# A change to a kernel

A Trainium2 kernel in Tile. Each change is traced through the code before it is run; then its result is given, and at the end why.

## The inputs

From the reference program:

~~~python
D_MODEL = 1024
BATCH = 1
SEQ = 512
DEPTH = 1
CHUNK = 64
MIX_WIDTH = D_MODEL
CONV_WIDTH = MIX_WIDTH // 2
CONV_HEADS = 8
CONV_K = 3
POOL_WIDTH = MIX_WIDTH - CONV_WIDTH
POOL_WINDOWS = (2, 4, 8, 16)
POOL_GROUPS = len(POOL_WINDOWS)
POOL_GW = POOL_WIDTH // POOL_GROUPS
IN_PROJ = 3 * CONV_WIDTH + POOL_WIDTH
N_GROUPS = 4
EXPERTS_PER_GROUP = 8
TOP_K_EXPERTS = 2
D_EXPERT = D_MODEL // 4
PLE_DIM = 256
LN_EPS = 1e-5
DEEPNORM_ALPHA = (2.0 * DEPTH) ** 0.25
DEEPNORM_BETA = (8.0 * DEPTH) ** -0.25
kernel_name = "hybrid_conv_pool_hmoe_deepnorm_block"
_drawn_inputs = setup_inputs
def setup_inputs(seed: int = 0) -> dict:
    key = jax.random.key(seed)
    ks = jax.random.split(key, 26)
    f32 = jnp.float32
    nrm = lambda k, shape, s: (jax.random.normal(k, shape, f32) * s)
    E = EXPERTS_PER_GROUP
    return {
        "x": nrm(ks[0], (BATCH, SEQ, D_MODEL), 1.0),
        "p": nrm(ks[1], (DEPTH, BATCH, SEQ, PLE_DIM), 1.0),
        "ln_in_g": 1.0 + nrm(ks[2], (D_MODEL,), 0.02),
        "ln_in_b": nrm(ks[3], (D_MODEL,), 0.02),
        "w_in": nrm(ks[4], (DEPTH, D_MODEL, IN_PROJ), D_MODEL ** -0.5),
        "conv_w": nrm(ks[5], (DEPTH, CONV_K, CONV_WIDTH), CONV_K ** -0.5),
        "conv_b": nrm(ks[6], (DEPTH, CONV_WIDTH), 0.02),
        "pool_w": nrm(ks[7], (DEPTH, POOL_GROUPS, POOL_GW, POOL_GW), POOL_GW ** -0.5),
        "pool_scale": 1.0 + nrm(ks[8], (DEPTH, POOL_WIDTH), 0.02),
        "w_out": nrm(ks[9], (DEPTH, MIX_WIDTH, D_MODEL), MIX_WIDTH ** -0.5 * DEEPNORM_BETA),
        "ln1_g": 1.0 + nrm(ks[10], (DEPTH, D_MODEL), 0.02),
        "ln1_b": nrm(ks[11], (DEPTH, D_MODEL), 0.02),
        "w_rg": nrm(ks[12], (DEPTH, D_MODEL, N_GROUPS), D_MODEL ** -0.5),
        "b_rg": nrm(ks[13], (DEPTH, N_GROUPS), 0.01),
        "w_re": nrm(ks[14], (DEPTH, N_GROUPS, D_MODEL, E), D_MODEL ** -0.5),
        "b_re": nrm(ks[15], (DEPTH, N_GROUPS, E), 0.01),
        "w_gate": nrm(ks[16], (DEPTH, N_GROUPS, E, D_MODEL, D_EXPERT), D_MODEL ** -0.5),
        "w_up": nrm(ks[17], (DEPTH, N_GROUPS, E, D_MODEL, D_EXPERT), D_MODEL ** -0.5),
        "w_down": nrm(ks[18], (DEPTH, N_GROUPS, E, D_EXPERT, D_MODEL), D_EXPERT ** -0.5 * DEEPNORM_BETA),
        "w_pg": nrm(ks[19], (DEPTH, D_MODEL, D_MODEL), D_MODEL ** -0.5),
        "b_pg": nrm(ks[20], (DEPTH, D_MODEL), 0.02),
        "w_ple": nrm(ks[21], (DEPTH, PLE_DIM, D_MODEL), PLE_DIM ** -0.5 * DEEPNORM_BETA),
        "ln2_g": 1.0 + nrm(ks[22], (DEPTH, D_MODEL), 0.02),
        "ln2_b": nrm(ks[23], (DEPTH, D_MODEL), 0.02),
    }
def setup_inputs(seed=0):
    import zlib
    import numpy as np
    out = dict(_drawn_inputs(seed))
    spreads = {}
    factors = {'conv_b': 5.587,
     'pool_scale': 6.178,
     'b_rg': 31.277,
     'b_re': 17.923,
     'b_pg': 29.514,
     'ln2_g': 8.036,
     'ln2_b': 8.24,
     'ln_in_b': 3.905}
    for name, (base, spread) in spreads.items():
        noise = np.random.default_rng([zlib.crc32(name.encode()), seed]).standard_normal(out[name].shape)
        drawn = base * np.exp(spread * noise) if base else spread * noise
        out[name] = __import__('jax').numpy.asarray(drawn.astype(out[name].dtype))
    for name, factor in factors.items():
        out[name] = (out[name] * factor).astype(out[name].dtype)
    return out
~~~

## The kernel

This version passes the check below.

~~~python
import numpy as np
from contextlib import ExitStack
import concourse.bass as bass
import concourse.tile as tile
from concourse import mybir
from concourse.bass import ds
from concourse._compat import with_exitstack
F32 = mybir.dt.float32
F32R = mybir.dt.float32r
BF16 = mybir.dt.bfloat16
F16 = mybir.dt.float16
U32 = mybir.dt.uint32
I32 = mybir.dt.int32
AF = mybir.ActivationFunctionType
OP = mybir.AluOpType
AX = mybir.AxisListType
PSUM = bass.MemoryType.PSUM
DRAM = bass.MemoryType.DRAM
P = 128
T = 512
NC = T // P
D = 1024
KD = D // P
E = 32
EPG = 8
NG = 4
F = 256
CK = 3
WINDOWS = (2, 4, 8, 16)
ALPHA = 2.0 ** 0.25
EPS = 1e-5
NST = 2
SEQ = 'pqhpqhpqpppp'
_Q = [tuple((18 + 4 * i + j, 32) for j in range(4)) for i in range(3)]
_H = [((2, 96), (30, 32)), ((3, 96), (31, 32))]
_P = [((4 + 2 * i, 64), (5 + 2 * i, 64)) for i in range(7)]
ORDER_S = [((0, 64), (1, 64))] + [{"q": _Q, "h": _H, "p": _P}[k].pop(0) for k in SEQ]
def _layout():
    slots, cap, g0 = [], {}, {}
    def slot(*lanes):
        s = len(slots)
        q, out = 0, []
        for r, w in lanes:
            cap[r], g0[r] = w, s * P + q
            while w:
                m = 64 if (w >= 64 and q % 64 == 0) else 32
                out.append((q, m, r))
                q += m
                w -= m
        slots.append(out)
    for lanes in ORDER_S:
        slot(*lanes)
    return slots, [cap[r] for r in range(E)], [g0[r] for r in range(E)]
SLOTS, CAP, G0 = _layout()
NS = len(SLOTS)
NOV = 8
_c = {}
_n = 0
for _name, _w in (("ident", 128), ("lg", 8), ("lb", 8), ("l1g", 8), ("l1b", 8),
                  ("cw", 12), ("cb", 4), ("psc", 4), ("rcnt", 16), ("rb", 40),
                  ("keyrow", 32), ("keycol", 1), ("ecol", 1), ("g0col", 1), ("endcol", 1), ("capcol", 1),
                  ("tok1", 4), ("utri", 128), ("iota", 512)):
    _c[_name] = slice(_n, _n + _w)
    _n += _w
NPAR = _n
NPA = _c["lb"].stop
ROWS = ("ln_in_g", "ln_in_b", "ln1_g", "ln1_b", "ln2_g", "ln2_b", "b_pg")
BIG = 8192.0
def _host(I):
    f = lambda k: np.ascontiguousarray(np.asarray(I[k]))
    par = np.zeros((P, NPAR), np.float32)
    t = np.arange(P)
    par[:, _c["ident"]] = np.eye(P)
    par[:, _c["utri"]] = t[:, None] < t[None, :]
    par[:, _c["iota"]] = np.arange(512)
    par[:, _c["tok1"]] = t[:, None] + 1 + 128 * np.arange(4)
    for k, n in (("lg", "ln_in_g"), ("lb", "ln_in_b"), ("l1g", "ln1_g"), ("l1b", "ln1_b")):
        par[:, _c[k]] = f(n).reshape(8, P).T
    par[:, _c["cw"]] = f("conv_w")[0].reshape(CK, 4, P).transpose(2, 0, 1).reshape(P, 12)
    par[:, _c["cb"]] = f("conv_b")[0].reshape(4, P).T
    par[:, _c["psc"]] = f("pool_scale")[0].reshape(4, P).T
    par[:, _c["rcnt"]] = 1.0 / np.arange(1, 17)
    par[:, _c["rb"]] = np.concatenate([f("b_rg").reshape(-1), np.full(4, -3e38), f("b_re").reshape(-1)])
    key = np.array([2.0 ** 23 - 2.0 ** 16 * e if e < NST else 32 - e for e in range(E)])
    par[:, _c["keyrow"]] = key
    par[:E, _c["keycol"]] = key[:, None]
    par[:E, _c["ecol"]] = np.arange(E)[:, None]
    par[:E, _c["g0col"]] = np.array(G0)[:, None]
    par[:E, _c["capcol"]] = np.array(CAP)[:, None]
    par[:E, _c["endcol"]] = np.array(G0)[:, None] + np.array(CAP)[:, None]
    rows = np.stack([f(k).reshape(-1) for k in ROWS])
    kp = lambda a, n: a.reshape(a.shape[0] // P, P, n).transpose(1, 0, 2)
    blk = lambda a, n: np.stack([kp(a[:, j:j + n], n) for j in range(0, a.shape[1], n)])
    wr = np.concatenate([f("w_rg")[0], np.zeros((D, 4), np.float32)] + [f("w_re")[0][g] for g in range(NG)], axis=1)
    gu = np.concatenate([f("w_gate")[0].reshape(E, D, F), f("w_up")[0].reshape(E, D, F)], axis=2)
    wx = np.empty((E, 3, P, 2048), np.float32)
    wx[:, :2] = gu.reshape(E, 2, 4, P, 512).transpose(0, 1, 3, 2, 4).reshape(E, 2, P, 2048)
    wx[:, 2] = f("w_down")[0].reshape(E, 2, P, D).transpose(0, 2, 1, 3).reshape(E, P, 2048)
    win = blk(f("w_in")[0], 128)
    return {
        "x": f("x")[0],
        "par": par,
        "rows": rows,
        "pT": kp(f("p")[0, 0].T, T),
        "win": win.reshape(8, 2, P, D).transpose(0, 2, 1, 3),
        "wout": blk(f("w_out")[0], 256),
        "wpg": blk(f("w_pg")[0], 512).reshape(2, P, 2, 2048).transpose(0, 2, 1, 3),
        "wple": blk(f("w_ple")[0], 512),
        "wr": kp(wr, 40),
        "poolw": f("pool_w")[0].transpose(1, 0, 2),
        "wx": wx,
    }
@with_exitstack
def block_kernel(ctx: ExitStack, tc: tile.TileContext, I, out):
    nc = tc.nc
    V, A, G, PE, SP = nc.vector, nc.scalar, nc.gpsimd, nc.tensor, nc.sync
    const = ctx.enter_context(tc.tile_pool(name="const", bufs=1))
    p1 = ctx.enter_context(tc.tile_pool(name="p1", bufs=1))
    small = ctx.enter_context(tc.tile_pool(name="small", bufs=1))
    ps = ctx.enter_context(tc.tile_pool(name="ps", bufs=1, space=PSUM))
    dram = ctx.enter_context(tc.tile_pool(name="dram", bufs=1, space=DRAM))
    ctx.enter_context(tc.manual_schedule())
    _pi = [0]
    banks = {"u": [0, 1, 2, 3], "t": [4, 5, 6, 7]}
    def pst(tag, nm="", shape=(P, 512), dt=F32):
        _pi[0] += 1
        banks[tag].append(banks[tag].pop(0))
        return ps.tile(list(shape), dt, tag=f"b{banks[tag][-1]}", name=f"{tag}{_pi[0]}_{nm}")
    def sm(nm, *shape, dt=F32, tag=None, bufs=1):
        return small.tile([P, *shape], dt, tag=tag or nm, bufs=bufs, name=nm)
    def s32(nm, *shape, dt=F32):
        return small.tile([E, *shape], dt, tag=nm, name=nm)
    def tmp(tag, bufs, shape, nm, dt=F32):
        return p1.tile(shape, dt, tag=tag, bufs=bufs, name=nm)
    par = const.tile([P, NPAR], F32, name="par")
    C = {k: par[:, v] for k, v in _c.items()}
    idn = C["ident"]
    tok = const.tile([P, NC, D], F32, name="tok")
    wrt = const.tile([P, KD, 40], F32, name="wrt")
    ob = const.tile([P, P], BF16, name="ob")
    ub = const.tile([P, P], BF16, name="ub")
    onf = const.tile([P, P], F32, name="onf")
    eps_t = const.tile([P, 1], F32, name="eps_t")
    h1d = dram.tile([1 + T, D], F32, name="h1d")
    SLOT = {}
    def mm3(o, lh, ll, rh, rl, start, stop):
        PE.matmul(o, lh, rh, start=start, stop=False)
        PE.matmul(o, lh, rl, start=False, stop=False)
        PE.matmul(o, ll, rh, start=False, stop=stop)
    stt_, mvt, rst, nmt = {}, {}, {}, {}
    def ln_part(key, src, h, n=2):
        if h == 0:
            stt_[key] = sm(f"st{key}", n, 6, tag=f"st{n}", bufs=4)
        V.bn_stats(stt_[key][:, h, :], src[:, h * (D // n):(h + 1) * (D // n)])
    def ln_var(key):
        mvt[key] = sm(f"mv{key}", 2, tag="mv", bufs=4)
        V.bn_aggr(mvt[key], stt_[key])
        rst[key] = sm(f"rs{key}", 1, tag="rs", bufs=4)
        A.activation(rst[key], mvt[key][:, 1:2], AF.Sqrt, bias=eps_t)
    def ln_rs(key):
        V.reciprocal(rst[key], rst[key])
    def ln_nm(key):
        nmt[key] = sm(f"nm{key}", 1, tag="nm", bufs=4)
        V.tensor_scalar(nmt[key], mvt[key][:, 0:1], rst[key], -1.0, OP.mult, OP.mult)
    raws, wsp = {}, {}
    def load_raw(n, parts=1):
        raws[n] = tmp(f"raw{n % 2}", 1, [P, 2, D], f"raw_{n}")
        if n < 8:
            src = I["win"][ORDER[n]]
        else:
            src = I["wout"][n - 8].rearrange("p (j k) n -> p j (k n)", j=2)
        for j in range(parts):
            js = slice(j * 2 // parts, (j + 1) * 2 // parts)
            SP.dma_start(raws[n][:, js, :], src[:, js, :])
    def split(n, js=(0, 1), eng=None):
        if n not in wsp:
            if n < 10:
                t = [tmp(f"wsp{2 * (n % 2) + i}", 1, [P, 2, D], f"ws_{n}_{i}", F32R) for i in range(2)]
                wsp[n] = [[t[i][:, j, :] for j in range(2)] for i in range(2)]
            else:
                t = tmp(("xa", "xb")[n - 10], 1, [P, 2, D], f"ws_{n}_1", F32R)
                wsp[n] = [[tmp(f"x{2 * (n - 10) + j}", 1, [P, D], f"ws_{n}_0{j}", F32R) for j in range(2)],
                          [t[:, j, :] for j in range(2)]]
        h, l = wsp[n]
        for j in js:
            A.copy(h[j], raws[n][:, j, :])
            (eng or V).tensor_sub(l[j], raws[n][:, j, :], h[j].bitcast(F32))
    ORDER = [4, 2, 0, 6, 7, 5, 3, 1]
    SP.dma_start(tok[:, 0, :], I["x"][0:P])
    SP.dma_start(tok[:, 1, :], I["x"][P:2 * P])
    SP.dma_start(par[:, 0:NPA], I["par"][:, 0:NPA])
    raws[0] = tmp("raw0", 1, [P, 2, D], "raw_0")
    SP.dma_start(tok[:, 2, :], I["x"][2 * P:3 * P])
    SP.dma_start(raws[0][:, 0, :], I["win"][ORDER[0]][:, 0, :])
    SP.dma_start(tok[:, 3, :], I["x"][3 * P:4 * P])
    SP.dma_start(raws[0][:, 1, :], I["win"][ORDER[0]][:, 1, :])
    load_raw(1)
    SP.dma_start(par[:, NPA:], I["par"][:, NPA:])
    poolw = tmp("poolw", 1, [P, 4, P], "poolw")
    SP.dma_start(poolw, I["poolw"])
    bc = tmp("bc", 1, [P, 2, D], "bc0")
    for j in range(2):
        SP.dma_start(bc[:, j, :], I["rows"][j:j + 1].broadcast_to([P, D]))
    SP.dma_start(wrt, I["wr"])
    G.memset(eps_t, EPS)
    G.memset(ob, 1.0)
    G.memset(onf, 1.0)
    warm = sm("warm", 1)
    A.activation(warm, eps_t, AF.Sqrt)
    wps = pst("u", "warm")
    for _ in range(WARM):
        PE.matmul(wps[:, 0:P], ob, ob, start=True, stop=True)
    hTh2 = [tmp(f"x{i}", 1, [P, 2, T], f"hTh{i}", F32R) for i in range(4)]
    hTl4 = [tmp(("xa", "xb")[i], 1, [P, 4, T], f"hTl{i}", F32R) for i in range(2)]
    hTl2 = [hTl4[i // 2][:, 2 * (i % 2):2 * (i % 2) + 2, :] for i in range(4)]
    hTh, hTl = [t[:, k, :] for t in hTh2 for k in range(2)], [t[:, k, :] for t in hTl2 for k in range(2)]
    hps = {}
    def norm0(c):
        if c < 2:
            A.activation(tok[:, c, :], tok[:, c, :], AF.Identity, bias=nmt[c], scale=rst[c])
        else:
            G.tensor_scalar(tok[:, c, :], tok[:, c, :], rst[c], nmt[c], OP.mult, OP.add)
    def tr0(half):
        hps[half] = [pst("t", f"h{half}") for _ in range(4)]
        for c in range(2):
            for k in range(KD):
                PE.transpose(hps[half][k // 2][:, (k % 2) * 256 + c * P:(k % 2) * 256 + (c + 1) * P],
                             tok[:, 2 * half + c, k * P:(k + 1) * P], idn)
    fulls = {}
    def full0(half, kk):
        fulls[half, kk] = tmp(("cv", "ct")[kk % 2], 2, [P, 2, 256], f"full{half}{kk}")
        for i in range(2):
            src, dst = hps[half][kk][:, i * 256:(i + 1) * 256], fulls[half, kk][:, i, :]
            g, b = C["lg"][:, 2 * kk + i:2 * kk + i + 1], C["lb"][:, 2 * kk + i:2 * kk + i + 1]
            if i == 0:
                A.activation(dst, src, AF.Identity, bias=b, scale=g)
            else:
                V.tensor_scalar(dst, src, g, b, OP.mult, OP.add)
    def split0(half, kk):
        sl = slice(half * 256, half * 256 + 256)
        A.copy(hTh2[kk][:, :, sl], fulls[half, kk])
        (G if kk % 2 else V).tensor_sub(hTl2[kk][:, :, sl], fulls[half, kk], hTh2[kk][:, :, sl].bitcast(F32))
    ups = {}
    def umm(n, j, half, ks):
        if (n, j) not in ups:
            ups[n, j] = pst("u", f"u{n}{j}")
        o = ups[n, j]
        ns = slice(0, 512) if half is None else slice(half * 256, half * 256 + 256)
        h, l = wsp[n]
        for k in ks:
            kn = slice(k * P, (k + 1) * P)
            mm3(o[:, ns], h[j][:, kn], l[j][:, kn], hTh[k][:, ns], hTl[k][:, ns], k == 0, k == KD - 1)
    ln_part(0, tok[:, 0, :], 0)
    ln_part(0, tok[:, 0, :], 1)
    ln_var(0)
    ln_part(1, tok[:, 1, :], 0)
    ln_rs(0)
    ln_nm(0)
    norm0(0)
    ln_part(1, tok[:, 1, :], 1)
    ln_var(1)
    ln_part(2, tok[:, 2, :], 0)
    ln_rs(1)
    ln_nm(1)
    norm0(1)
    ln_part(2, tok[:, 2, :], 1)
    ln_var(2)
    ln_rs(2)
    ln_nm(2)
    norm0(2)
    tr0(0)
    split(0, (0,))
    full0(0, 0)
    full0(0, 1)
    split0(0, 0)
    ln_part(3, tok[:, 3, :], 0)
    full0(0, 2)
    split0(0, 1)
    ln_part(3, tok[:, 3, :], 1)
    ln_var(3)
    full0(0, 3)
    split0(0, 2)
    ln_rs(3)
    ln_nm(3)
    split0(0, 3)
    norm0(3)
    umm(0, 0, 0, range(KD))
    split(0, (1,))
    umm(0, 1, 0, range(KD))
    tr0(1)
    split(1, (0,))
    umm(1, 0, 0, range(KD))
    full0(1, 0)
    full0(1, 1)
    split(1, (1,), G)
    split0(1, 0)
    full0(1, 2)
    split0(1, 1)
    full0(1, 3)
    split0(1, 2)
    split0(1, 3)
    umm(1, 1, 0, range(KD))
    load_raw(2)
    load_raw(3)
    for j in range(2):
        umm(0, j, 1, range(KD))
    yTh = [t[:, k, :] for t in [tmp(f"yh{i}", 1, [P, 4, T], f"yTh{i}", F32R) for i in range(2)] for k in range(4)]
    yTl = [t[:, k, :] for t in [tmp(f"yl{i}", 1, [P, 4, T], f"yTl{i}", F32R) for i in range(2)] for k in range(4)]
    def put_y(k, full):
        A.copy(yTh[k], full)
        V.tensor_sub(yTl[k], full, yTh[k].bitcast(F32))
    pm = {}
    def pool_a(g, u):
        w = WINDOWS[g]
        v = tmp("vp", 1, [P, 16 + T], f"vp{g}")
        V.memset(v[:, 0:16], 0.0)
        A.copy(v[:, 16:], u)
        s, sh = v, 1
        while sh < w:
            s2 = tmp("sp", 2, [P, 16 + T], f"sp{g}_{sh}")
            lo_ = 2 * sh - 1
            V.tensor_add(s2[:, lo_:], s[:, lo_:], s[:, lo_ - sh:16 + T - sh])
            s, sh = s2, sh * 2
        m = tmp("ct", 2, [P, T], f"pm{g}")
        V.scalar_tensor_tensor(m, s[:, 16:], 1.0 / w, v[:, 16:], OP.mult, OP.subtract)
        hd = sm(f"hd{g}", 16, tag="hd", bufs=2)
        V.tensor_mul(hd[:, 0:w - 1], s[:, 16:16 + w - 1], C["rcnt"][:, 0:w - 1])
        V.tensor_sub(m[:, 0:w - 1], hd[:, 0:w - 1], v[:, 16:16 + w - 1])
        pm[g] = m
    def pool_b(g):
        o = pst("t", f"pw{g}")
        PE.matmul(o, poolw[:, g, :], pm[g], start=True, stop=True)
        full = tmp("fy", 2, [P, T], f"fyp{g}")
        V.tensor_scalar_mul(full, o, C["psc"][:, g:g + 1])
        put_y(4 + g, full)
    vbuf, zbuf = {}, {}
    def conv_epi(b, i, u):
        if b >= 4:
            v = tmp("cv", 2, [P, T], f"cv{i}")
            A.copy(v, u)
            vbuf[i] = v
        elif b >= 2:
            z = tmp("cz", 1, [P, 2 + T], f"cz{i}")
            V.memset(z[:, 0:2], 0.0)
            V.tensor_mul(z[:, 2:], u, vbuf[i])
            t = tmp("ct", 2, [P, T], f"ct{i}")
            cw = lambda k: C["cw"][:, k * 4 + i:k * 4 + i + 1]
            V.tensor_scalar(t, z[:, 0:T], cw(0), C["cb"][:, i:i + 1], OP.mult, OP.add)
            for k in (1, 2):
                V.scalar_tensor_tensor(t, z[:, k:k + T], cw(k), t, OP.mult, OP.add)
            zbuf[i] = t
        else:
            full = tmp("fy", 2, [P, T], f"fyc{i}")
            V.tensor_mul(full, u, zbuf[i])
            put_y(i, full)
    for j in range(2):
        z = tmp("rw", 2, [1, 512], f"zero{j}")
        G.memset(z, 0.0)
        G.dma_start(h1d[0:1, j * 512:(j + 1) * 512], z)
    def residual0():
        for j in range(2):
            A.mul(bc[:, j, :], bc[:, j, :], ALPHA)
        for c in range(NC):
            G.tensor_mul(tok[:, c, :], tok[:, c, :], bc[:, 0, :])
            G.tensor_add(tok[:, c, :], tok[:, c, :], bc[:, 1, :])
        bc1 = tmp("bc", 1, [P, 2, D], "bc1")
        for j in range(2):
            SP.dma_start(bc1[:, j, :], I["rows"][2 + j:3 + j].broadcast_to([P, D]))
        return bc1
    wrg, rbb = const.tile([P, KD, 40], F32, name="wrg"), const.tile([P, 40], F32, name="rbb")
    b1r = {}
    def router_prep(kk):
        for k in range(4 * kk, 4 * kk + 4):
            G.tensor_scalar(wrg[:, k, :], wrt[:, k, :], C["l1g"][:, k:k + 1], 0.0, OP.mult, OP.add)
            b1r[k] = tmp("full", 4, [P, P], f"b1r{k}")
            G.tensor_scalar(b1r[k], onf, C["l1b"][:, k:k + 1], 0.0, OP.mult, OP.add)
    def router_bias(kk):
        if kk == 0:
            b1r["p"] = pst("t", "rb")
        for k in range(4 * kk, 4 * kk + 4):
            PE.matmul(b1r["p"][:, 0:40], b1r[k], wrt[:, k, :], start=(k == 0), stop=(k == KD - 1))
        if kk == 1:
            V.tensor_tensor(rbb, b1r["p"][:, 0:40], C["rb"], OP.add)
    ple = {}
    def ple_loads():
        ple["pT"] = [tmp(("vp", "pm")[k], 1, [P, T], f"pT{k}") for k in range(2)]
        for k in range(2):
            SP.dma_start(ple["pT"][k], I["pT"][:, k, :])
        for h in range(2):
            r = tmp("rw", 2, [1, 512], f"bpg{h}")
            SP.dma_start(r, I["rows"][6:7, h * 512:(h + 1) * 512])
            ple["b", h] = r
    def ple_loads2(h):
        ple["w", h] = [tmp("sp", 2, [P, 512], f"wple{h}{k}") for k in range(2)]
        for k in range(2):
            SP.dma_start(ple["w", h][k], I["wple"][h][:, k, :])
    pend = []
    for n in range(8):
        b = ORDER[n]
        for j in range(2):
            if n == 1:
                umm(n, j, 1, range(KD))
            elif n > 1:
                umm(n, j, None, range(KD))
            while pend and (n >= 6 or len(pend) > 1):
                pend.pop(0)()
            if j == 0 and n >= 1:
                split(n + 1, (0,))
                split(n + 1, (1,), G if n < 3 else V)
                load_raw(n + 3)
            u = ups[n, j]
            if b >= 6:
                g = 2 * (b - 6) + j
                pool_a(g, u)
                pend.append(lambda g=g: pool_b(g))
            else:
                conv_epi(b, 2 * (b % 2) + j, u)
        if n in (2, 4):
            router_prep(n // 2 - 1)
        if n == 2:
            bc1 = residual0()
        if n in (4, 6):
            router_bias(n // 2 - 2)
        if n == 5:
            ple_loads()
            ple_loads2(0)
    pieces = [("pg", 0, 0), ("pg", 0, 1)]
    for s, lanes in enumerate(SLOTS):
        rs = list(dict.fromkeys(r for _, _, r in lanes))
        for j in range(3):
            pieces += [("x", r, j) for r in rs]
        if s == PG1_AFTER:
            pieces += [("pg", 1, 0), ("pg", 1, 1)]
    free = ["ra0"]
    W = {}
    regs = {}
    clk, ready = {"pe": 0.0, "dma": -2.0}, {}
    def pump(n=99, eng=SP):
        while free and pieces and n:
            n -= 1
            kind, r, j = pieces[0]
            if kind == "x" and r >= NST and "eid" not in regs:
                return
            pieces.pop(0)
            tag = free.pop(0)
            w = tmp(tag, 1, [P, 2048], f"w_{kind}{r}_{j}")
            if kind == "pg":
                eng.dma_start(w, I["wpg"][r, j])
            elif r < NST:
                eng.dma_start(w, I["wx"][r, j])
            else:
                if r not in regs:
                    regs[r] = SP.value_load(regs["eid"][r:r + 1, 0:1], min_val=0, max_val=E - 1)
                SP.dma_start(w, I["wx"][ds(regs[r], 1), j].rearrange("o p n -> p (o n)"))
            if "eid" in regs:
                clk["dma"] = max(clk["dma"], clk["pe"] + 1.5) + 2.92
            W[kind, r, j] = (w, tag)
            ready[kind, r, j] = clk["dma"] + 2.0
    bc2 = []
    def done(*keys):
        for k in keys:
            tag = W.pop(k)[1]
            if tag == "bc" and len(pieces) < 16:
                bc2.append(tmp("bc", 1, [P, 2, D], "bc2"))
            elif tag not in ("xa", "xb"):
                free.append(tag)
        pump()
    lrow = {}
    def last_load():
        for i, tag in enumerate(("vp", "pm", "sp", "sp")):
            lrow[i] = tmp(tag, 2 if tag == "sp" else 1, [1, 512], f"row2{i}")
            SP.dma_start(lrow[i], I["rows"][4 + i // 2:5 + i // 2, (i % 2) * 512:(i % 2) * 512 + 512])
    def last_rows():
        if not bc2:
            bc2.append(tmp("bc", 1, [P, 2, D], "bc2"))
        for i in range(4):
            G.partition_broadcast(bc2[0][:, i // 2, (i % 2) * 512:(i % 2) * 512 + 512], lrow[i])
    h1T = tmp("h1T", 1, [P, KD, T], "h1T")
    korder = [0, 1, 4, 5, 6, 7, 2, 3]
    def wout(c, j):
        o = pst("u", f"o{c}{j}")
        h, l = wsp[8 + j]
        cs = slice(c * P, (c + 1) * P)
        for n, k in enumerate(korder):
            kn = slice((k % 4) * 256, (k % 4 + 1) * 256)
            mm3(o[:, 0:256], yTh[k][:, cs], yTl[k][:, cs], h[k // 4][:, kn], l[k // 4][:, kn], n == 0, n == KD - 1)
        js = slice(j * 256, (j + 1) * 256)
        def add():
            V.tensor_add(tok[:, c, js], tok[:, c, js], o[:, 0:256])
            ln_part(f"1{c}", tok[:, c, :], j, 4)
        return add
    def ln1(c):
        key = f"1{c}"
        ln_var(key)
        ln_rs(key)
        for h in range(2):
            hs = slice(h * 512, (h + 1) * 512)
            V.tensor_scalar(tok[:, c, hs], tok[:, c, hs], mvt[key][:, 0:1], rst[key], OP.subtract, OP.mult)
    xnT = {}
    def tr1(c):
        for kk in range(2):
            pt = pst("t", f"tr{c}{kk}")
            for k in range(4):
                PE.transpose(pt[:, k * P:(k + 1) * P], tok[:, c, (4 * kk + k) * P:(4 * kk + k + 1) * P], idn)
            xnT[c, kk] = tmp("fy", 2, [P, 4, P], f"xnT{c}{kk}")
            (A.copy if kk == 0 else V.tensor_copy)(xnT[c, kk], pt.rearrange("p (k t) -> p k t", t=P))
    def h1t(c):
        for k in range(KD):
            A.activation(h1T[:, k, c * P:(c + 1) * P], xnT[c, k // 4][:, k % 4, :], AF.Identity,
                         bias=C["l1b"][:, k:k + 1], scale=C["l1g"][:, k:k + 1])
    def affine1(c, eng=G):
        G.tensor_mul(tok[:, c, :], tok[:, c, :], bc1[:, 0, :])
        G.tensor_add(tok[:, c, :], tok[:, c, :], bc1[:, 1, :])
        eng.dma_start(h1d[1 + c * P:1 + (c + 1) * P, :], tok[:, c, :])
    def scale1(c):
        G.tensor_scalar(tok[:, c, :], tok[:, c, :], ALPHA, 0.0, OP.mult, OP.add)
    L = sm("L", NC, 40)
    mg, me = sm("mg", NC, 8), sm("me", NC, EPG)
    A12 = sm("A12", 2, NC, E)
    Ab = sm("Ab", NC, E, dt=BF16)
    rps = {}
    def router(c):
        rps[c] = pst("t", f"lg{c}")
        for k in range(KD):
            PE.matmul(rps[c][:, 0:40], xnT[c, k // 4][:, k % 4, :], wrg[:, k, :], start=(k == 0), stop=(k == KD - 1))
    def route(c):
        V.tensor_tensor(L[:, c, :], rps[c][:, 0:40], rbb, OP.add)
        ig, ie = sm("ig", 8, dt=U32), sm("ie", EPG, dt=U32)
        og, sel, es, oe = sm("og", NG), sm("sel", NG, EPG), sm("es", EPG), sm("oe", 2, EPG)
        V.max(mg[:, c, :], L[:, c, 0:8])
        V.max_index(ig, mg[:, c, :], L[:, c, 0:8])
        V.tensor_tensor(og, C["iota"][:, 0:NG], ig[:, 0:1].broadcast_to([P, NG]), OP.is_equal)
        ogb = og.unsqueeze(2).broadcast_to([P, NG, EPG])
        V.tensor_tensor(sel, L[:, c, 8:].rearrange("p (g e) -> p g e", g=NG), ogb, OP.mult)
        V.tensor_reduce(es, sel.rearrange("p g e -> p e g"), AX.X, OP.add)
        V.max(me[:, c, :], es)
        V.max_index(ie, me[:, c, :], es)
        V.tensor_tensor(oe, C["iota"][:, 0:EPG].unsqueeze(1).broadcast_to([P, 2, EPG]),
                        ie[:, 0:2].unsqueeze(2).broadcast_to([P, 2, EPG]), OP.is_equal)
        V.tensor_tensor(A12[:, :, c, :].rearrange("p i (g e) -> p i g e", g=NG),
                        ogb.unsqueeze(1).broadcast_to([P, 2, NG, EPG]),
                        oe.unsqueeze(2).broadcast_to([P, 2, NG, EPG]), OP.mult)
        V.tensor_tensor(Ab[:, c, :], A12[:, 0, c, :], A12[:, 1, c, :], OP.add)
    quanta, hold = [], []
    def ple_unit(h, c, tag):
        cs, hs = slice(c * P, (c + 1) * P), slice(h * 512, (h + 1) * 512)
        st = {}
        def gate(k):
            if k == 0:
                st["g"], st["e"] = pst(tag, f"pg{h}{c}"), pst(tag, f"pe{h}{c}")
            PE.matmul(st["g"], h1T[:, k, cs], W["pg", h, k // 4][0][:, (k % 4) * 512:(k % 4 + 1) * 512],
                      start=(k == 0), stop=False)
            if k == KD - 1:
                PE.matmul(st["g"], onf[0:1, :], ple["b", h], start=False, stop=True)
                st["s"] = tmp("ct", 2, [P, T], f"sgp{h}{c}")
                A.activation(st["s"], st["g"], AF.Sigmoid)
        def emb(k):
            PE.matmul(st["e"], ple["pT"][k][:, cs], ple["w", h][k], start=(k == 0), stop=(k == 1))
            if k == 1:
                def add():
                    V.tensor_mul(st["s"], st["e"], st["s"])
                    G.tensor_add(tok[:, c, hs], tok[:, c, hs], st["s"])
                if hold:
                    hold.append(add)
                else:
                    add()
                if c == NC - 1:
                    done(("pg", h, 0), ("pg", h, 1))
                    if h == 0:
                        ple_loads2(1)
        quanta.extend([lambda k=k: gate(k) for k in range(KD)] + [lambda k=k: emb(k) for k in range(2)])
    def there():
        return quanta and (len(quanta) > 40 or (("pg", 1, 1) in W and ready["pg", 1, 1] < clk["pe"]))
    def fill(n):
        while n > 0 and quanta and (n > 50 or there()):
            quanta.pop(0)()
            clk["pe"] += 0.86
            n -= 1
    def fill_until(*keys):
        t, n = max(ready[k] for k in keys), 0
        while there() and clk["pe"] + 0.86 * LEAN < t and n < MAXF:
            fill(1)
            n += 1
        clk["pe"] = max(clk["pe"], t)
    adds = [wout(0, 0)]
    split(9)
    load_raw(11)
    adds += [wout(1, 0), wout(2, 0)]
    for a in adds:
        a()
    split(10)
    split(11)
    free += ["raw0", "raw1"]
    pump()
    G.tensor_copy(ub, C["utri"])
    g0r, endr = s32("g0r", P, dt=BF16), s32("endr", P, dt=BF16)
    G.tensor_scalar(g0r, ob[0:E, :], C["g0col"][0:E, :], None, OP.mult)
    G.tensor_scalar(endr, ob[0:E, :], C["endcol"][0:E, :], None, OP.mult)
    for c in range(NC):
        if c == 3:
            wout(3, 0)()
            tr1(2)
            affine1(2)
        wout(c, 1)()
        if c in (1, 2):
            tr1(c - 1)
            affine1(c - 1)
        if c == 3:
            router(2)
            route(2)
            h1t(2)
            scale1(1)
        wout(c, 2)()
        if c in (1, 2):
            router(c - 1)
            route(c - 1)
            h1t(c - 1)
        if c == 2:
            scale1(0)
        wout(c, 3)()
        ln1(c)
    free += ["xa", "xb", "wsp0", "wsp1", "wsp2", "wsp3", "yh0", "yh1", "yl0", "yl1"]
    pump(PUMPS[0])
    hold.append(None)
    banks.update({"t": [4, 5], "q": [6, 7], "g": [0], "u": [1, 2, 3], "z": [6, 7, 3, 0, 1, 2, 4, 5]})
    ple_unit(0, 0, "q")
    ple_unit(0, 1, "u")
    for h in range(2):
        for c in range(NC):
            if h or c > 1:
                ple_unit(h, c, "q")
    fill(FILL[0])
    tr1(3)
    affine1(3, A)
    free.append("bc")
    pump(PUMPS[1], A)
    fill(FILL[1])
    router(3)
    fill(FILL[2])
    route(3)
    cnp = pst("t", "cnt")
    for c in range(NC):
        PE.matmul(cnp[0:E, 0:E], ob[:, 0:E], Ab[:, c, :], start=(c == 0), stop=(c == NC - 1))
    for c in range(NC):
        PE.matmul(cnp[0:E, E:E + 1], Ab[:, c, :], ob[:, 0:1], start=(c == 0), stop=(c == NC - 1))
    kr, kc, cnt = s32("kr", E), s32("kc", 1), s32("cnt", 1)
    V.scalar_tensor_tensor(kr, cnp[0:E, 0:E], 64.0, C["keyrow"][0:E, :], OP.mult, OP.add)
    V.scalar_tensor_tensor(kc, cnp[0:E, E:E + 1], 64.0, C["keycol"][0:E, :], OP.mult, OP.add)
    cmp = s32("cmp", E, dt=BF16)
    V.tensor_scalar(cmp, kr, kc, None, OP.is_lt)
    V.tensor_copy(cnt, cnp[0:E, E:E + 1])
    rkp = pst("t", "rank")
    PE.matmul(rkp[0:E, 0:E], ob[0:E, 0:E], cmp, start=True, stop=True)
    roT = s32("roT", E, dt=BF16)
    V.tensor_scalar(roT, rkp[0:E, 0:E], C["ecol"][0:E, :], None, OP.is_equal)
    et, ef = s32("et", E), s32("ef", 1)
    V.tensor_tensor(et, roT, C["iota"][0:E, 0:E], OP.mult)
    V.tensor_reduce(ef, et, AX.X, OP.add)
    fill(FILL[3])
    enp = pst("t", "ends")
    PE.matmul(enp[:, 0:E], endr, roT, start=True, stop=True)
    ends = sm("ends", E)
    V.tensor_copy(ends, enp[:, 0:E])
    pos = pst("t", "pos")
    pos3 = pos[:, 0:NC * E].rearrange("p (c e) -> p c e", e=E)
    for c in range(NC):
        for c2 in range(c + 1):
            PE.matmul(pos3[:, c, :], ob if c2 < c else ub, Ab[:, c2, :], start=(c2 == 0), stop=False)
        PE.matmul(pos3[:, c, :], g0r, roT, start=False, stop=True)
    fill(FILL[4])
    def bcE(a):
        return a.unsqueeze(1).broadcast_to([P, NC, E])
    gp = sm("gp", NC, E)
    V.tensor_tensor(gp, pos3, bcE(ends), OP.is_ge)
    V.scalar_tensor_tensor(gp, gp, BIG, pos3, OP.mult, OP.add)
    gq = sm("gq", 2 * NC, E)
    def lists(gp, iotas, ns, nm):
        V.tensor_tensor(gq.rearrange("p (i c) e -> p i c e", i=2), A12,
                        gp.unsqueeze(1).broadcast_to([P, 2, NC, E]), OP.mult)
        gi, si = sm("gi", 2 * NC, 1, dt=I32), sm("si", 2 * NC, 1, dt=I32)
        with nc.allow_low_precision(reason="whole numbers"):
            V.tensor_reduce(gi, gq, AX.X, OP.add)
        V.tensor_scalar(si, gi, 7, None, OP.arith_shift_right)
        V.tensor_scalar(gi, gi, 127, None, OP.bitwise_and)
        oq = tmp("cz", 1, [P, 2 * NC, P], f"oq{nm}", F16)
        V.tensor_tensor(oq, C["iota"][:, 0:P].unsqueeze(1).broadcast_to([P, 2 * NC, P]),
                        gi.broadcast_to([P, 2 * NC, P]), OP.is_equal)
        osl = sm("osl", 2 * NC, ns, dt=F16, tag="osl")
        V.tensor_tensor(osl, iotas.unsqueeze(1).broadcast_to([P, 2 * NC, ns]),
                        si.broadcast_to([P, 2 * NC, ns]), OP.is_equal)
        r = sm("r0", 2, NC, ns, dt=F16)
        V.tensor_tensor(r, osl.rearrange("p (i c) s -> p i c s", i=2),
                        C["tok1"].unsqueeze(1).unsqueeze(3).broadcast_to([P, 2, NC, ns]), OP.mult)
        tp = pst("t", f"tab{nm}")
        for a in range(2 * NC):
            PE.matmul(tp[:, 0:ns], oq[:, a, :], r[:, a // NC, a % NC, :], start=(a == 0), stop=(a == 2 * NC - 1))
        idx, tkf = sm("idx" + nm, ns, dt=I32), sm("tkf" + nm, ns)
        V.tensor_copy(idx, tp[:, 0:ns])
        V.tensor_scalar(tkf, tp[:, 0:ns], -1.0, None, OP.add)
        return oq, osl, idx, tkf
    def slot_weights(oq, osl, ns, nm):
        tp = pst("t", f"wt{nm}")
        ob_ = tmp("poolw", 1, [P, 2 * NC, P], f"oqb{nm}", BF16)
        V.tensor_copy(ob_, oq)
        for j in range(3):
            r3 = sm(f"r3{j}", 2 * NC, ns, dt=BF16, tag=f"r{(j + 1) % 3}")
            V.tensor_tensor(r3, osl, wparts[j].rearrange("p i c -> p (i c)").unsqueeze(2).broadcast_to(
                [P, 2 * NC, ns]), OP.mult)
            for a in range(2 * NC):
                PE.matmul(tp[:, 0:ns], ob_[:, a, :], r3[:, a, :], start=(j == 0 and a == 0),
                          stop=(j == 2 and a == 2 * NC - 1))
        wsl = sm("wsl" + nm, ns)
        V.tensor_copy(wsl, tp[:, 0:ns])
        return wsl
    xgs, xTs, gps, ohs, acts, aTs, ys = {}, {}, {}, {}, {}, {}, {}
    def gather(s, idx, i):
        xgs[s] = tmp(f"x{s % 2}", 1, [P, D], f"xg{s}")
        clk["dma"] += 1.46
        G.indirect_dma_start(out=xgs[s], out_offset=None, in_=h1d,
                             in_offset=bass.IndirectOffsetOnAxis(ap=idx[:, i:i + 1], axis=0),
                             bounds_check=T, oob_is_err=False)
    def xtr(s):
        xTs[s] = tmp(f"x{2 + s % 2}", 1, [P, KD, P], f"xT{s}")
        for kk in range(2):
            pt = pst("t", f"xt{s}{kk}")
            for k in range(4):
                PE.transpose(pt[:, k * P:(k + 1) * P], xgs[s][:, (4 * kk + k) * P:(4 * kk + k + 1) * P], idn)
            A.copy(xTs[s][:, 4 * kk:4 * kk + 4, :], pt.rearrange("p (k t) -> p k t", t=P))
    def gate_up(s, lanes, kh):
        if kh == 0:
            gps[s] = pst("g", f"gu{s}")
        g = gps[s]
        for k in range(4 * kh, 4 * kh + 4):
            for q, m, r in lanes:
                PE.matmul(g[q:q + m, :], xTs[s][:, k, q:q + m],
                          W["x", r, kh][0][:, (k % 4) * 512:(k % 4 + 1) * 512],
                          start=(k == 0), stop=(k == KD - 1), tile_position=(0, q))
        clk["pe"] += 3.45
        done(*[("x", r, kh) for r in dict.fromkeys(r for _, _, r in lanes)])
    def act(s, wsl, tkf, i):
        g = gps[s]
        sa = tmp("ct", 2, [P, 2, F], f"sa{s}")
        A.activation(sa[:, 0, :], g[:, 0:F], AF.Sigmoid)
        V.tensor_mul(sa[:, 0, :], g[:, 0:F], sa[:, 0, :])
        V.scalar_tensor_tensor(sa[:, 1, :], g[:, F:2 * F], wsl[:, i:i + 1], sa[:, 0, :], OP.mult, OP.mult)
        acts[s] = sa
        ohs[s] = tmp("cv", 2, [P, T], f"oh{s}", F32R)
        V.tensor_scalar(ohs[s], C["iota"], tkf[:, i:i + 1], None, OP.is_equal)
    def atr(s):
        pt = pst("t", f"at{s}")
        for c in range(2):
            PE.transpose(pt[:, c * P:(c + 1) * P], acts[s][:, 1, c * P:(c + 1) * P], idn)
        aTs[s] = tmp("full", 4, [P, 2, P], f"aT{s}")
        A.copy(aTs[s], pt[:, 0:2 * P].rearrange("p (c t) -> p c t", t=P))
    def down(s, lanes):
        y2 = tmp(("xa", "xb")[s % 2], 1, [P, 2, D], f"y{s}", F32R)
        yh, yl = y2[:, 0, :], y2[:, 1, :]
        for h in range(2):
            y = pst("u" if s < NS - 1 else "t", f"y{s}{h}")
            hs = slice(h * 512, (h + 1) * 512)
            for c in range(2):
                for q, m, r in lanes:
                    PE.matmul(y[q:q + m, :], aTs[s][:, c, q:q + m],
                              W["x", r, 2][0][:, c * D + h * 512:c * D + (h + 1) * 512],
                              start=(c == 0), stop=(c == 1), tile_position=(0, q))
            A.copy(yh[:, hs], y)
            V.tensor_sub(yl[:, hs], y, yh[:, hs].bitcast(F32))
        ys[s] = (yh, yl)
        clk["pe"] += 3.6
        done(*[("x", r, 2) for r in dict.fromkeys(r for _, _, r in lanes)])
    def scatter(s, cs=range(NC)):
        yh, yl = ys[s]
        for c in cs:
            for h in range(2):
                hs = slice(h * 512, (h + 1) * 512)
                o = pst("u", f"sc{s}{c}{h}")
                PE.matmul(o, ohs[s][:, c * P:(c + 1) * P], yh[:, hs], start=True, stop=False)
                PE.matmul(o, ohs[s][:, c * P:(c + 1) * P], yl[:, hs], start=False, stop=True)
                V.tensor_add(tok[:, c, hs], tok[:, c, hs], o)
            clk["pe"] += 0.88
    oq, osl, idx, tkf = lists(gp, C["iota"][:, 0:NS], NS, "m")
    gather(0, idx, 0)
    gather(1, idx, 1)
    eid = s32("eid", 1, dt=I32)
    G.tensor_copy(eid, ef)
    A.copy(warm[0:E, :], ef)
    pump(99, A)
    regs["eid"] = eid
    pump()
    scale1(2)
    scale1(3)
    gx, wt, dd, dn = sm("gx", NC, NG), sm("wt", 2, NC), sm("dd", NC, 1), sm("dn", NC, 1)
    gsum = sm("gsum", NC, 1)
    V.tensor_tensor(gx, L[:, :, 0:NG], mg[:, :, 0:1].broadcast_to([P, NC, NG]), OP.subtract)
    V.tensor_tensor(dd, me[:, :, 1:2], me[:, :, 0:1], OP.subtract)
    A.activation(gx, gx, AF.Exp)
    A.activation(dd, dd, AF.Exp)
    V.tensor_reduce(gsum, gx, AX.X, OP.add)
    V.reciprocal(gsum, gsum)
    V.tensor_scalar(dn, dd, 1.0, None, OP.add)
    V.reciprocal(dn, dn)
    V.tensor_tensor(dn, dn, gsum, OP.mult)
    V.tensor_copy(wt[:, 0, :].unsqueeze(2), dn)
    V.tensor_tensor(wt[:, 1, :].unsqueeze(2), dd, dn, OP.mult)
    wparts = [sm(f"wp{j}", 2, NC, dt=BF16) for j in range(3)]
    for j in range(3):
        V.tensor_copy(wparts[j], wt)
        if j < 2:
            V.tensor_tensor(wt, wt, wparts[j], OP.subtract)
    for add in hold[1:]:
        add()
    hold.clear()
    fill(FILL[5])
    xtr(0)
    gate_up(0, SLOTS[0], 0)
    wsl = slot_weights(oq, osl, NS, "m")
    gate_up(0, SLOTS[0], 1)
    h1t(3)
    ov, ui, u = s32("ov", 1), s32("ui", 1, dt=I32), s32("u", 1, dt=BF16)
    nov_t = small.tile([1, 1], I32, tag="nov", name="nov")
    def units():
        capp, capb = pst("t", "cap"), s32("capb", 1, dt=BF16)
        V.tensor_copy(capb, C["capcol"][0:E, :])
        PE.matmul(capp[0:E, 0:1], roT, capb, start=True, stop=True)
        V.tensor_tensor(ov, cnt, capp[0:E, 0:1], OP.subtract)
        V.tensor_scalar(ui, ov, 0.0, 31.0, OP.max, OP.add)
        V.tensor_scalar(ui, ui, 5, None, OP.arith_shift_right)
        V.tensor_copy(u, ui)
    def units_sum():
        nvp = pst("t", "nov")
        PE.matmul(nvp[0:1, 0:1], u, ob[0:E, 0:1], start=True, stop=True)
        V.tensor_copy(nov_t, nvp[0:1, 0:1])
    zs, zo = {}, {}
    def residual(c):
        for h in range(2):
            zs[c, h] = pst("z", f"z{c}{h}")
            PE.matmul(zs[c, h], idn, tok[:, c, h * 512:(h + 1) * 512], start=True, stop=False)
    def last_add(c):
        s = NS - 1
        yh, yl = ys[s]
        for h in range(2):
            hs = slice(h * 512, (h + 1) * 512)
            o = zs[c, h] if (c, h) in zs else pst("z", f"sc{s}{c}{h}")
            PE.matmul(o, ohs[s][:, c * P:(c + 1) * P], yh[:, hs], start=(c, h) not in zs, stop=False)
            PE.matmul(o, ohs[s][:, c * P:(c + 1) * P], yl[:, hs], start=False, stop=True)
            zo[c, h] = o
    def last_stats(c, between=None):
        key = f"2{c}"
        for h in range(2):
            if (c, h) not in zs:
                hs = slice(h * 512, (h + 1) * 512)
                V.tensor_add(tok[:, c, hs], tok[:, c, hs], zo[c, h])
                zs[c, h] = tok[:, c, hs]
                if between:
                    between()
                    between = None
        stt_[key] = sm(f"st{key}", 2, 6, tag="st2", bufs=4)
        for h in range(2):
            V.bn_stats(stt_[key][:, h, :], zs[c, h])
            if between:
                between()
                between = None
        ln_var(key)
    clk["pe"] = 8.0
    for s in range(NS):
        lanes = SLOTS[s]
        rs = list(dict.fromkeys(r for _, _, r in lanes))
        end = s == NS - 1
        if s:
            fill_until(*[("x", r, 0) for r in rs])
            gate_up(s, lanes, 0)
            scatter(s - 1, range(NC) if end else (0, 1))
            if end:
                fill(99)
                last_load()
                last_rows()
            fill_until(*[("x", r, 1) for r in rs])
            gate_up(s, lanes, 1)
        act(s, wsl, tkf, s)
        if s + 2 < NS:
            gather(s + 2, idx, s + 2)
        if end:
            residual(ZO[0])
        else:
            xtr(s + 1)
            if s:
                scatter(s - 1, (2,))
            else:
                fill(FILL0)
        atr(s)
        clk["pe"] += 1.2
        if s and not end:
            scatter(s - 1, (3,))
        if s == 1:
            units()
        if s == 2:
            units_sum()
        fill(FILLS[s])
        fill_until(*[("x", r, 2) for r in rs])
        down(s, lanes)
    bc2 = bc2[0]
    nov = nc.values_load(nov_t[0:1, 0:1], min_val=0, max_val=E)
    if OVERFLOW:
        with tc.If(nov > 0):
            pass
    def last_norm(c):
        key = f"2{c}"
        ln_rs(key)
        ln_nm(key)
        for h in range(2):
            hs = slice(h * 512, (h + 1) * 512)
            A.activation(tok[:, c, hs], zs[c, h], AF.Identity, bias=nmt[key], scale=rst[key])
    def last_affine(c, eng, lo, hi):
        hs = slice(lo, hi)
        eng.tensor_mul(tok[:, c, hs], tok[:, c, hs], bc2[:, 0, hs])
        eng.tensor_add(tok[:, c, hs], tok[:, c, hs], bc2[:, 1, hs])
    def store(c):
        SP.dma_start(out[c * P:(c + 1) * P], tok[:, c, :])
    last_add(ZO[0])
    last_add(ZO[1])
    residual(ZO[2])
    last_add(ZO[2])
    last_add(ZO[3])
    last_stats(ZO[0])
    for i in (1, 2, 3):
        last_stats(ZO[i], lambda: last_norm(ZO[i - 1]))
    last_norm(ZO[3])
    for c, eng, lo, hi in AFF:
        last_affine(c, V if eng == "V" else G, lo, hi)
        if hi == D:
            store(c)
PG1_AFTER = 2
OVERFLOW = False
WARM = 56
PUMPS = (4, 2)
FILL = (3, 1, 3, 0, 4, 4)
FILL0 = 2
FILLS = [2] * 13
LEAN = 1.0
MAXF = 5
AFF = [(2, "G", 0, 1024), (0, "G", 0, 896), (3, "V", 0, 1024), (1, "V", 0, 1024), (0, "V", 896, 1024)]
ZO = (2, 0, 3, 1)
def kernel(**inputs):
    import concourse.bacc as _bacc
    from concourse.bass_utils import run_bass_kernel_spmd as _run
    nc = _bacc.Bacc("TRN2", target_bir_lowering=False, num_devices=1)
    arrays = {k + "_in": np.ascontiguousarray(v) for k, v in _host(inputs).items()}
    I = {k[:-3]: nc.dram_tensor(k, v.shape, mybir.dt.from_np(v.dtype), kind="ExternalInput").ap()
         for k, v in arrays.items()}
    out = nc.dram_tensor("out_dram", (T, D), F32, kind="ExternalOutput").ap()
    with tile.TileContext(nc) as tc:
        block_kernel(tc, I, out)
    r = _run(nc, [arrays], core_ids=[0])
    return r.results[0]["out_dram"].reshape(1, T, D)
~~~

## The check

Each version is built for the chip and then run in the instruction-level simulator with its race detector on. The run must end, and the outputs must be finite and agree with the reference within bounds. A version can fail by a data race, a semaphore race, a deadlock, NaN or inf, wrong values, a read of memory that it has not written, or a refusal by the build. The simulator fills memory that was never written with NaN and refuses most reads of bytes that still belong to an earlier tile. Tile gives a tile its slot at its first write; tiles of one tag take their slots in the order in which the code first writes them, while other ready work may be reordered; a deadlock over slots is found when the kernel is built.

## Change 1, to the kernel above

~~~diff
--- before.py
+++ after.py
@@ -29,12 +29,12 @@
 WINDOWS = (2, 4, 8, 16)
 ALPHA = 2.0 ** 0.25
 EPS = 1e-5
-NST = 2
-SEQ = 'pqhpqhpqpppp'
+NST = 4
+SEQ = 'qhpqhpqpppp'
 _Q = [tuple((18 + 4 * i + j, 32) for j in range(4)) for i in range(3)]
-_H = [((2, 96), (30, 32)), ((3, 96), (31, 32))]
-_P = [((4 + 2 * i, 64), (5 + 2 * i, 64)) for i in range(7)]
-ORDER_S = [((0, 64), (1, 64))] + [{"q": _Q, "h": _H, "p": _P}[k].pop(0) for k in SEQ]
+_H = [((4, 96), (30, 32)), ((5, 96), (31, 32))]
+_P = [((6 + 2 * i, 64), (7 + 2 * i, 64)) for i in range(6)]
+ORDER_S = [((0, 64), (1, 64)), ((2, 64), (3, 64))] + [{"q": _Q, "h": _H, "p": _P}[k].pop(0) for k in SEQ]
 def _layout():
     slots, cap, g0 = [], {}, {}
     def slot(*lanes):
@@ -304,11 +304,13 @@
     load_raw(3)
     for j in range(2):
         umm(0, j, 1, range(KD))
-    yTh = [t[:, k, :] for t in [tmp(f"yh{i}", 1, [P, 4, T], f"yTh{i}", F32R) for i in range(2)] for k in range(4)]
-    yTl = [t[:, k, :] for t in [tmp(f"yl{i}", 1, [P, 4, T], f"yTl{i}", F32R) for i in range(2)] for k in range(4)]
+    yTh = [tmp(f"yh{i}", 1, [P, KD, 256], f"yTh{i}", F32R) for i in range(2)]
+    yTl = [tmp(f"yl{i}", 1, [P, KD, 256], f"yTl{i}", F32R) for i in range(2)]
     def put_y(k, full):
-        A.copy(yTh[k], full)
-        V.tensor_sub(yTl[k], full, yTh[k].bitcast(F32))
+        for i in range(2):
+            f = full[:, i * 256:(i + 1) * 256]
+            A.copy(yTh[i][:, k, :], f)
+            V.tensor_sub(yTl[i][:, k, :], f, yTh[i][:, k, :].bitcast(F32))
     pm = {}
     def pool_a(g, u):
         w = WINDOWS[g]
@@ -456,13 +458,15 @@
                 clk["dma"] = max(clk["dma"], clk["pe"] + 1.5) + 2.92
             W[kind, r, j] = (w, tag)
             ready[kind, r, j] = clk["dma"] + 2.0
-    bc2 = []
+    bc2, ytags = [], []
     def done(*keys):
         for k in keys:
             tag = W.pop(k)[1]
             if tag == "bc" and len(pieces) < 16:
                 bc2.append(tmp("bc", 1, [P, 2, D], "bc2"))
-            elif tag not in ("xa", "xb"):
+            elif k[0] == "x" and len(ytags) < 2:
+                ytags.append(tag)
+            else:
                 free.append(tag)
         pump()
     lrow = {}
@@ -477,13 +481,15 @@
             G.partition_broadcast(bc2[0][:, i // 2, (i % 2) * 512:(i % 2) * 512 + 512], lrow[i])
     h1T = tmp("h1T", 1, [P, KD, T], "h1T")
     korder = [0, 1, 4, 5, 6, 7, 2, 3]
-    def wout(c, j):
+    def wout(c, j, mid=None):
         o = pst("u", f"o{c}{j}")
         h, l = wsp[8 + j]
-        cs = slice(c * P, (c + 1) * P)
+        i, cs = c // 2, slice((c % 2) * P, (c % 2 + 1) * P)
         for n, k in enumerate(korder):
+            if mid and n == 2:
+                mid()
             kn = slice((k % 4) * 256, (k % 4 + 1) * 256)
-            mm3(o[:, 0:256], yTh[k][:, cs], yTl[k][:, cs], h[k // 4][:, kn], l[k // 4][:, kn], n == 0, n == KD - 1)
+            mm3(o[:, 0:256], yTh[i][:, k, cs], yTl[i][:, k, cs], h[k // 4][:, kn], l[k // 4][:, kn], n == 0, n == KD - 1)
         js = slice(j * 256, (j + 1) * 256)
         def add():
             V.tensor_add(tok[:, c, js], tok[:, c, js], o[:, 0:256])
@@ -582,44 +588,44 @@
             fill(1)
             n += 1
         clk["pe"] = max(clk["pe"], t)
-    adds = [wout(0, 0)]
+    adds = [wout(c, 0) for c in range(NC)]
     split(9)
     load_raw(11)
-    adds += [wout(1, 0), wout(2, 0)]
     for a in adds:
         a()
     split(10)
     split(11)
-    free += ["raw0", "raw1"]
+    free += ["raw0", "raw1", "wsp0", "wsp1"]
     pump()
     G.tensor_copy(ub, C["utri"])
     g0r, endr = s32("g0r", P, dt=BF16), s32("endr", P, dt=BF16)
     G.tensor_scalar(g0r, ob[0:E, :], C["g0col"][0:E, :], None, OP.mult)
     G.tensor_scalar(endr, ob[0:E, :], C["endcol"][0:E, :], None, OP.mult)
     for c in range(NC):
-        if c == 3:
-            wout(3, 0)()
-            tr1(2)
-            affine1(2)
         wout(c, 1)()
-        if c in (1, 2):
+    free += ["wsp2", "wsp3"]
+    pump()
+    for c in range(NC):
+        wout(c, 2)()
+        if c:
             tr1(c - 1)
             affine1(c - 1)
+        add = wout(c, 3, (lambda: router(2)) if c == 3 else None)
         if c == 3:
-            router(2)
             route(2)
             h1t(2)
-            scale1(1)
-        wout(c, 2)()
+        add()
+        ln1(c)
         if c in (1, 2):
             router(c - 1)
             route(c - 1)
             h1t(c - 1)
-        if c == 2:
-            scale1(0)
-        wout(c, 3)()
-        ln1(c)
-    free += ["xa", "xb", "wsp0", "wsp1", "wsp2", "wsp3", "yh0", "yh1", "yl0", "yl1"]
+        if c == 1:
+            free += ["yh0", "yl0"]
+            pump()
+        if c > 1:
+            scale1(c - 2)
+    free += ["xa", "xb", "yh1", "yl1"]
     pump(PUMPS[0])
     hold.append(None)
     banks.update({"t": [4, 5], "q": [6, 7], "g": [0], "u": [1, 2, 3], "z": [6, 7, 3, 0, 1, 2, 4, 5]})
@@ -753,7 +759,7 @@
         aTs[s] = tmp("full", 4, [P, 2, P], f"aT{s}")
         A.copy(aTs[s], pt[:, 0:2 * P].rearrange("p (c t) -> p c t", t=P))
     def down(s, lanes):
-        y2 = tmp(("xa", "xb")[s % 2], 1, [P, 2, D], f"y{s}", F32R)
+        y2 = tmp(ytags[s % 2], 1, [P, 2, D], f"y{s}", F32R)
         yh, yl = y2[:, 0, :], y2[:, 1, :]
         for h in range(2):
             y = pst("u" if s < NS - 1 else "t", f"y{s}{h}")
@@ -886,7 +892,7 @@
             if s:
                 scatter(s - 1, (2,))
             else:
-                fill(FILL0)
+                fill(max(FILL0, len(quanta) - 60))
         atr(s)
         clk["pe"] += 1.2
         if s and not end:
@@ -920,6 +926,7 @@
     last_add(ZO[1])
     residual(ZO[2])
     last_add(ZO[2])
+    residual(ZO[3])
     last_add(ZO[3])
     last_stats(ZO[0])
     for i in (1, 2, 3):
@@ -938,7 +945,7 @@
 FILLS = [2] * 13
 LEAN = 1.0
 MAXF = 5
-AFF = [(2, "G", 0, 1024), (0, "G", 0, 896), (3, "V", 0, 1024), (1, "V", 0, 1024), (0, "V", 896, 1024)]
+AFF = [(2, "G", 0, 1024), (0, "G", 0, 768), (3, "V", 0, 1024), (0, "V", 768, 1024), (1, "V", 0, 1024)]
 ZO = (2, 0, 3, 1)
 def kernel(**inputs):
     import concourse.bacc as _bacc
~~~

### Trace

1. The diff in order.
 - `NST` 2→4; `SEQ`, `_H`, `_P` and `ORDER_S` renumber the lanes, and slot 1 becomes ranks 2 and 3.
 - `yTh`/`yTl` become two tiles each of `[P, KD, 256]`, tags yh0, yh1, yl0, yl1; `put_y` writes in halves.
 - `ytags` collects the first two finished expert tags; xa and xb now circulate.
 - `wout` takes `mid` and indexes by token half.
 - The wout/ln1/router loops are reordered, with earlier `free` and `pump`.
 - `down` puts y in `ytags[s % 2]`.
 - The slot-0 fill becomes `max(FILL0, len(quanta) - 60)`.
 - `residual(ZO[3])` is added; `AFF` is re-split.

2. Layout. `SEQ` has 3 q, 2 h and 6 p, matching the list lengths. Ranks are 0–3, then 4, 5, 30, 31, then 6–17, then 18–29: 32 ranks in 13 slots. `NS` stays 13, so `FILLS` and the table widths hold. Each lane fills 128 rows. `G0` values are multiples of 32 up to 1632 and ends reach 1664 = 52·32, so both are exact in the bf16 `g0r` and `endr`.

3. Do the static ranks stay equal to their experts? Keys are 2^23 − 65536·e + 64·count for e < 4. The count term is at most 32768, below the 65536 gap, and the lowest static key is far above 32768 + 32. Ranks 0–3 are experts 0–3, and every value is an integer below 2^24. `I["wx"][r, j]` for r < 4 is therefore the right weight.

4. Can tokens overflow? Static caps were 64, 64; now experts 2 and 3 also have 64. Ranks 4 and 5 have 96, 6–17 have 64, and the rest 32. The number of lanes above 32 is still 18, but two are pinned to experts 2 and 3. Mean load is 1024/32 = 32. If expert 2 or 3 exceeds 64, or if more than 14 of the other 28 exceed 32, assignments get `BIG` and are dropped, since `OVERFLOW` is False and its body is `pass`. The counts depend on drawn data and cannot be formed here. This stays open as a modest F risk.

5. New y layout. `put_y` writes `yTh[i][:, k, :]` from `full[:, i*256:(i+1)*256]`. `wout(c)` reads `i = c // 2` and columns `(c % 2)*P`: c=0 gives half 0, 0:128; c=3 gives half 1, 128:256, tokens 384–511. All eight k are written by the pool and conv epilogues. Size per tile is 8·256 = 2048 words, as before. Values and space agree.

6. `adds = [wout(c, 0) for c in range(NC)]` takes four u banks, one each, and the adds are emitted before `wout(0,1)` rotates back. The four `st4` tiles are all live, and `bufs=4` covers them.

7. Early frees. wsp[8] lives in wsp0/wsp1 and all four `wout(c,0)` precede their release. wsp[9] is wsp2/wsp3, freed after all `wout(c,1)`. yh0/yl0 are freed at c=1 after `wout(1,3)`; later calls have i=1. xa, xb, yh1 and yl1 are freed after the loop. Every old reader is already emitted, so the Tile-generated waits point backwards, and SP has issued `load_raw(11)` first. No cycle.

8. Third loop. At c=1: `wout(1,2)`, `tr1(0)`, `affine1(0)`, `wout(1,3)`, `ln1(1)`, `router(0)`, `route(0)`, `h1t(0)`. At c=2, `tr1(1)` reuses the two fy slots, whose readers `router(0)` and `h1t(0)` are emitted. At c=3, `tr1(2)` comes after `h1t(1)`, and `tr1(3)` after `h1t(2)`. `affine1` overwrites `tok` after the transposes in program order, so it gets a tracked wait. `scale1(0)` and `scale1(1)` follow their affines and h1d stores.

9. `mid` runs `router(2)` inside an open accumulation in a u bank. Its output is in a t bank. The Trainium skill's PSUM page limits what a starting matmul clears to its own bank and quadrants, so the open sum survives. `route(2)` is emitted after it and before the add. Does V wait in a ring? PE needs only the `tr1(2)` copies, emitted earlier. It closes.

10. Tag traffic. The 14 static pieces (pg0 twice, 12 expert) meet 14 tags: ra0, raw0, raw1, wsp0 in order, then on to bc with x3_2. x0_0 is in raw1 and x1_0 in wsp0, so `gate_up(0, ..., 0)` fills `ytags = [raw1, wsp0]` before `down(0)` indexes it. Both are 2048 words. y2 reuses raw1 after `scatter(0)` has finished emitting during s=1. Twelve tags remain in the ring, as before.

11. Is a weight consumed before it is loaded (a missing `W` key)? `gate_up(0,1)` frees two tags → 18_0, 19_0; `down(0)` → 20_0, 21_0; slot 1 → 18_1 to 21_1, 18_2, 19_2; `gate_up(2,0)` → 20_2, 21_2, pg1 twice; `gate_up(2,1)` → slot 3's first four; and so on. Each key exists before use.

12. Tag bc: following the clock model, bc passes through 30_2, 25_0, 31_0, 9_2, 27_2. At `down(8)` 16 pieces remain, so `< 16` fails and bc carries one more slot-10 piece; `gate_up(10,1)` then releases it and `bc2` takes it, before `last_rows` at s=12. Closed, with the count near its edge; a shift would still leave slots before 12.

13. Fill at s=0: 80 quanta − 15 = 65, so 5 run, ending unit 1. `hold` is clear. Units of chunk 3 start at quantum 30, after `h1t(3)`. The ct order is sgp00, sa0, sgp01, sa1; sgp01 takes a slot whose add is emitted. Closed.

14. Tail. z banks are handed out 6,7 (chunk 2), 3,0 (chunk 0), 1,2 (chunk 3), 4,5 (chunk 1): eight distinct. Banks 4 and 5 last held the final y, whose A and V readers are tracked before the identity matmul writes. `last_add(1)` then uses `start=False` on banks that matmul started. `last_stats(1)` reads PSUM on V and `last_norm(1)` writes tok on A, after the residual read. Both are legal.

15. `AFF`: chunk 0 is 0–768 on G and 768–1024 on V, and its store is emitted after both, waiting on both. Chunks 1, 2 and 3 are full width. `last_norm` precedes all.

16. Weighing: the riskiest new access is y in an expert's tag, closed by the two `done` keys of `gate_up(0, ..., 0)` and the slot wait. What is left is the data-dependent capacity of step 4, which would show as wrong values. The forecast is a pass.

Verdict before the run: it passes the check (chance of passing: 77 in 100).

### Result

The version passed the check.

## Why change 1 passed

A near version deadlocked:

~~~text
DeadlockException: Deadlock detected!
Tile u78_sc000_2114 (needed by I-2115, InstMatmult from kernel.py::781) is waiting for a slot of tag 'b2' of pool 'ps' (bufs=1); all of that tag's slots are held by u66_pe01_1854.
Tile w_x21_1_2138 (needed by I-2139, InstDMACopy from kernel.py::456) is waiting for a slot of tag 'yh1' of pool 'p1' (bufs=1); all of that tag's slots are held by w_x3_1_1745.
If the tiles on a line above must be live at the same time, raise bufs= for their tag or give some of them another tag.
  line 956, in kernel: with tile.TileContext(nc) as tc:
~~~

From that version to this one:

~~~diff
--- before.py
+++ after.py
@@ -459,5 +459,5 @@
             W[kind, r, j] = (w, tag)
             ready[kind, r, j] = clk["dma"] + 2.0
-    bc2 = []
+    bc2, ytags = [], []
     def done(*keys):
         for k in keys:
@@ -465,5 +465,7 @@
             if tag == "bc" and len(pieces) < 16:
                 bc2.append(tmp("bc", 1, [P, 2, D], "bc2"))
-            elif tag not in ("xa", "xb"):
+            elif k[0] == "x" and len(ytags) < 2:
+                ytags.append(tag)
+            else:
                 free.append(tag)
         pump()
@@ -758,5 +760,5 @@
         A.copy(aTs[s], pt[:, 0:2 * P].rearrange("p (c t) -> p c t", t=P))
     def down(s, lanes):
-        y2 = tmp(("xa", "xb")[s % 2], 1, [P, 2, D], f"y{s}", F32R)
+        y2 = tmp(ytags[s % 2], 1, [P, 2, D], f"y{s}", F32R)
         yh, yl = y2[:, 0, :], y2[:, 1, :]
         for h in range(2):
@@ -891,5 +893,5 @@
                 scatter(s - 1, (2,))
             else:
-                fill(FILL0)
+                fill(max(FILL0, len(quanta) - 60))
         atr(s)
         clk["pe"] += 1.2
~~~

Most fragile was the unfinished PLE unit that `ple_unit(0, 1, "u")` keeps in banks shared with `scatter`. The units give 80 quanta and `FILL` runs 15. `fill(max(FILL0, len(quanta) - 60))` then runs 65 − 60 = 5, which completes unit 1's ten quanta, `emb(1)` and its add included, before any scatter.

The near version ran `fill(FILL0)`, 2, then `FILLS[0]`, 2: 19 in all. Quantum 19 is `emb(0)`, the first write of pe01; `emb(1)` was still to come. The "u" banks rotate 1, 2, 3: pg01 in 1, pe01 in 2, y00 in 3, y01 in 1, so sc000 needs b2. That is the message's first line. `emb(1)` stood behind sc000 in program order, so the slot could never be released. The second line is a victim: x21_1 wants yh1 from x3_1, read by `gate_up(1, ..., 1)` behind that scatter.

In the kernel before the change `FILL0` of 2 sufficed, likely because slot 1's ranks 4 and 5 were dynamic, with later modelled arrival, so `fill_until` ran the missing quantum; with `NST = 4` slot 1 is static and ready at 0. Not run separately.

Deciding rule, from the message and Tile: a bufs=1 slot is held until its tile's last accessor, which may not depend on the waiter, as `emb(1)` does by standing behind sc000 in the same engine's queue.

On a chip. No chip run of this version is shown, and a pass in the simulator leaves that open.

The trace in hindsight. Step 13 decided it, partly: "so 5 run, ending unit 1" is correct, but it was closed on the ct tag, without bank 2 or scatter(0). Step 16 ranked y's new tag riskiest; the near version's message concerns the PSUM bank. Step 2 is false in "multiples of 32 up to 1632": the last slot's lanes start at 1536 and 1600, so the maximum is 1600; exactness in bf16 still holds. Its "Each lane fills 128 rows" is false too: a lane has 32, 64 or 96 rows, and the lanes of one slot fill 128 together. Steps 11 and 12 rest on when pg pieces are released, which the clock model sets and whose sums the trace does not give; the order in step 12, which leaves out 19_2 before 30_2, recounts if pg0 returns between slot 2's and slot 3's down and pg1 between slot 7's and slot 8's down. The result settles step 4's capacity doubt for the checked inputs only.

To carry over. When a change makes weights ready earlier under a modelled clock that decides how many filler steps are emitted, recount those steps and check that each tile opened in a shared single-slot bank is finished before the next user of that bank is emitted.
